# A change to a kernel

A Trainium2 kernel in raw Bass. Each change is traced through the code before it is run; then its result is given, and at the end why.

## The inputs

From the reference program:

~~~python
D_MODEL = 2048
BATCH = 1
SEQ = 256
DEPTH = 1
GRID_W = 64
MIX_WIDTH = D_MODEL
NA_WIDTH = D_MODEL // 4
NA_HEAD_DIM = 64
NA_HEADS = NA_WIDTH // NA_HEAD_DIM
NA_WIN_ROWS = 8
NA_WIN_COLS = 16
RW_WIDTH = 3 * D_MODEL // 8
RW_HEAD_DIM = 64
RW_HEADS = RW_WIDTH // RW_HEAD_DIM
DECAY_LORA = 64
ICLR_LORA = 64
GATE_LORA = 128
RET_WIDTH = MIX_WIDTH - NA_WIDTH - RW_WIDTH
RET_HEAD_DIM = 128
RET_HEADS = RET_WIDTH // RET_HEAD_DIM
RET_CHUNK = 128
NA_IN_COLS = 3 * NA_WIDTH
RW_IN_COLS = 3 * RW_WIDTH + 2 * DECAY_LORA + 2 * ICLR_LORA + GATE_LORA
RET_IN_COLS = 4 * RET_WIDTH
IN_COLS = NA_IN_COLS + RW_IN_COLS + RET_IN_COLS
D_FF = 4 * D_MODEL
NORM_EPS = 1e-6
LNX_EPS = 64e-5
kernel_name = 'hybrid_natten_rwkv7_retention_encoder'
_drawn_inputs = setup_inputs
def setup_inputs(seed: int = 0) -> dict:
    key = jax.random.key(seed)
    ks = jax.random.split(key, 24)
    f32 = jnp.float32
    def nrm(k, shape, scale):
        return jax.random.normal(k, shape, f32) * scale
    def gain(k, shape, base=1.0):
        return base + 0.05 * jax.random.normal(k, shape, f32)
    return {
        'x': nrm(ks[0], (BATCH, SEQ, D_MODEL), 1.0),
        'pre_mix_g': gain(ks[1], (DEPTH, D_MODEL)),
        'w_in': nrm(ks[2], (DEPTH, D_MODEL, IN_COLS), D_MODEL ** -0.5),
        'na_rpb': nrm(ks[3], (DEPTH, NA_HEADS, 2 * NA_WIN_ROWS - 1, 2 * NA_WIN_COLS - 1), 0.5),
        'rw_mu_prev': jax.random.uniform(ks[4], (DEPTH, RW_IN_COLS), f32, 0.0, 0.5),
        'rw_mu_next': jax.random.uniform(ks[5], (DEPTH, RW_IN_COLS), f32, 0.0, 0.5),
        'rw_w0': jax.random.uniform(ks[6], (DEPTH, 2, RW_WIDTH), f32, -4.0, 1.0),
        'rw_w2': nrm(ks[7], (DEPTH, 2, DECAY_LORA, RW_WIDTH), 0.5 * DECAY_LORA ** -0.5),
        'rw_a0': nrm(ks[8], (DEPTH, 2, RW_WIDTH), 0.5),
        'rw_a2': nrm(ks[9], (DEPTH, 2, ICLR_LORA, RW_WIDTH), 0.5 * ICLR_LORA ** -0.5),
        'rw_k_k': gain(ks[10], (DEPTH, RW_WIDTH), 0.85),
        'rw_k_a': gain(ks[11], (DEPTH, RW_WIDTH), 1.0),
        'rw_r_k': nrm(ks[12], (DEPTH, RW_HEADS, RW_HEAD_DIM), 0.1),
        'rw_g2': nrm(ks[13], (DEPTH, GATE_LORA, RW_WIDTH), GATE_LORA ** -0.5),
        'rw_lnx_g': gain(ks[14], (DEPTH, RW_WIDTH)),
        'rw_lnx_b': nrm(ks[15], (DEPTH, RW_WIDTH), 0.02),
        'w_out': nrm(ks[16], (DEPTH, MIX_WIDTH, D_MODEL), MIX_WIDTH ** -0.5),
        'post_mix_g': gain(ks[17], (DEPTH, D_MODEL)),
        'pre_mlp_g': gain(ks[18], (DEPTH, D_MODEL)),
        'w_up': nrm(ks[19], (DEPTH, D_MODEL, D_FF), D_MODEL ** -0.5),
        'w_down': nrm(ks[20], (DEPTH, D_FF, D_MODEL), D_FF ** -0.5),
        'post_mlp_g': gain(ks[21], (DEPTH, D_MODEL)),
    }
def setup_inputs(seed=0):
    import zlib
    import numpy as np
    out = dict(_drawn_inputs(seed))
    spreads = {}
    factors = {'rw_w2': 2.84, 'rw_k_k': 4.04, 'rw_lnx_b': 5.356}
    for name, (base, spread) in spreads.items():
        noise = np.random.default_rng([zlib.crc32(name.encode()), seed]).standard_normal(out[name].shape)
        drawn = base * np.exp(spread * noise) if base else spread * noise
        out[name] = __import__('jax').numpy.asarray(drawn.astype(out[name].dtype))
    for name, factor in factors.items():
        out[name] = (out[name] * factor).astype(out[name].dtype)
    return out
~~~

## The kernel

This version passes the check below. Parts that the changes do not touch are left out, as marked.

~~~python
from contextlib import ExitStack
import math
import numpy as np
import concourse.bass as bass
from concourse import mybir
ALU = mybir.AluOpType
ACT = mybir.ActivationFunctionType
F32 = mybir.dt.float32
F32R = mybir.dt.float32r
AX_X = mybir.AxisListType.X
ds = bass.ds
P = 128
T = 256
TT = T // P
D = 2048
KT = D // P
NA_W, RW_W, RET_W = D // 4, 3 * D // 8, 3 * D // 8
NA_HEADS, NA_HD = NA_W // 64, 64
GRID_W, ROWS, WIN = 64, T // 64, 16
NA_T, RW_CT, RET_CT = 3 * NA_W // P, RW_W // P, RET_W // P
RW_T = 3 * RW_CT + 3
RET_T = 4 * RET_CT
W_IN_T = NA_T + RW_T + RET_T
FF = 4 * D
FF_T = FF // P
C = 64
NC = T // C
LEVELS = [2, 4, 8, 16, 32]
EPS, LNX_EPS = 1e-6, 64e-5
# ... lines 30 to 33 left out
OUT_FIRST = W_IN_T
UP_FIRST = OUT_FIRST + KT
# ... lines 36 to 93 left out
def layer(nc, x, pre_mix_g, w_in, na_rpb, rw_mu_prev, rw_mu_next, rw_w0, rw_w2, rw_a0, rw_a2, rw_k_k, rw_k_a,
          rw_r_k, rw_g2, rw_lnx_g, rw_lnx_b, w_out, post_mix_g, pre_mlp_g, w_up, w_down, post_mlp_g,
          cst_d, decay_d, out):
    with ExitStack() as ctx:
# ... lines 98 to 110 left out
        small = sb("small", [P, 256])
        ARENA = 23680
        arena = sb("arena", [P, ARENA])
        psum = ctx.enter_context(nc.psum_tensor("psum", [P, 8, 512], F32))
        bank = [psum[:, b] for b in range(8)]
# ... lines 116 to 143 left out
        L = a0_ + 7680
        x_in = cut(L, TT, D)
        x_n = cut(L + 4096, TT, D)
# ... lines 147 to 155 left out
        e_exc = cut(L + 768, T)
        e_inv = cut(L + 1024, T)
        kd = cut(L + 1280, 2, T)
        bn = cut(L + 1792, T)
# ... lines 160 to 162 left out
        bk = cut(L + 2304, 2, NC, 3 * C)
# ... lines 164 to 167 left out
        ar, bms, az, bkt, uv, ec = [], [], [], [], [], []
# ... lines 169 to 179 left out
        znr = cut(0, NA_T + RET_T, T)
# ... lines 181 to 185 left out
        W_ = L + 6400
        v_na = cut(W_, TT, NA_W)
        q_s = cut(W_ + 1024, T)
# ... lines 189 to 193 left out
        silu_s = cut(9216, RET_CT, T)
# ... lines 195 to 198 left out
        junk = cut(W_ + 3968, TT, P)
        y_f = cut(W_, RET_CT, T)
        u = cut(0, FF_T, T)
        x1 = cut(16384, TT, D)
        gains = cut(20480, D)
        relu_t = cut(22528, 2, 512)
# ... lines 205 to 217 stand in the diff
            "bias_ready", "vna_done", "vna_ready", "k_copied", "q_ready", "sc_done", "mx_ready", "p_ready", "rinv_ready",
# ... lines 219 to 227 stand in the diff
            quads = count // 4
            for n in range(begun, 2):
                convert(first + n, 0)
            with eng.Fori(0, quads - 1) as i:
                for pair in range(2):
                    convert(first + 2 * pair + 2, i)
                    convert(first + 2 * pair + 3, i)
                    if drain:
                        drain(pair, i)
            rest = [first + n for n in range(4 * quads - 2, count)]
            pairs = list(range(2 * quads - 2, (count + 1) // 2))
            while rest or pairs:
                for n in rest[:2]:
                    convert(n, 0)
                rest = rest[2:]
                if then and len(pairs) == 1:
                    then()
                if pairs and drain:
                    drain(pairs[0], 0)
                pairs = pairs[1:]
# ... lines 248 to 253 left out
        def stand(eng, name, value, passed):
            eng.wait_ge(s[name], value)
            eng.sem_inc(s[passed], 1)
        def tile_of(view, i):
            return view[:, ds(i, 1), :].rearrange("p a t -> p (a t)")
# ... lines 259 to 278 left out
        def mixers(eng, turn):
            with eng.Fori(0, NA_T // 3 - 1) as i:
                turn(i, True, True)
            turn(NA_T // 3 - 1, True)
            for i in range(NA_T // 3, RET_CT):
                turn(i, False)
        def chunks(view):
            return view.rearrange("p (c t) -> p c t", t=C)
# ... lines 287 to 293 stand in the diff
                            ("kk", rw_k_k), ("ka", rw_k_a), ("rk", rw_r_k.rearrange("l h c -> l (h c)")),
                            ("lg", rw_lnx_g), ("lb", rw_lnx_b)):
                a, b = VEC[name]
                sp.dma_start(vstage[a:b, :], v.rearrange("l (t p) -> (l t) p", p=P)).then_inc(s["vec_in"], 16)
            def fetch(c, i, src, wait=True):
                if wait:
                    sp.wait_ge(s["lo_done"], 4 * i + c - RAW + 1)
                dst = raw[:, c % RAW, :]
                if len(src.shape) == 3:
                    dst = dst.rearrange("p (k c) -> p k c", k=KT)
                sp.dma_start(dst, src).then_inc(raw_in[c % RAW], 16)
# ... lines 305 to 312 left out
            for n in range(RAW):
                fetch(n, 0, columns(w_in_v, NA_T + n), wait=False)
# ... lines 315 to 318 left out
            sp.wait_ge(s["z_ready"], 2 * RW_CT)
            sp.wait_ge(s["y_added"], 2 * RW_CT - 2)
# ... lines 321 to 323 left out
            sp.wait_ge(s["y_rw_ready"], 1)
            for i in range(ROWS):
                half = GRID_W * (i % 2)
                for r in range(ROWS):
                    src = bass.AP(tensor=na_rpb.tensor, offset=(r - i + 7) * 31 + WIN - 1 - (GRID_W - 1),
                                  ap=[[1, GRID_W], [15 * 31, NA_HEADS], [1, GRID_W]])
                    dst = bias[half:half + GRID_W, :, i // 2, r * GRID_W:(r + 1) * GRID_W]
                    sp.dma_start(dst, src).then_inc(s["bias_in"], 16)
            sp.dma_start(flip, decay_d[:, RET_CT * 3 * P:]).then_inc(s["flip_in"], 16)
            sp.dma_start(decay.rearrange("p h x -> p (h x)"), decay_d[:, 0:RET_CT * 3 * P]).then_inc(s["decay_in"], 16)
# ... lines 334 to 339 left out
            sp.wait_ge(s["y_na_lo"], NA_T // 3)
            sp.wait_ge(s["y_lo"], RW_CT + RET_CT)
            sp.dma_start(x1, x[0].rearrange("(t p) d -> p t d", p=P)).then_inc(s["x_again"], 16)
            sp.dma_start(gains, post_mix_g.broadcast_to([P, D])).then_inc(s["gain_in"], 16)
# ... lines 344 to 346 left out
            sp.wait_ge(s["x1_ready"], TT)
            sp.dma_start(gains, post_mlp_g.broadcast_to([P, D])).then_inc(s["gain_in"], 16)
# ... lines 349 to 351 left out
            for t in range(TT):
                sp.wait_ge(s["o_ready"], t + 1)
                sp.dma_start(out[0, t * P:(t + 1) * P, :], o_sb[:, t]).then_inc(s["out_written"], 16)
            sp.wait_ge(s["out_written"], 16 * TT)
        @block.gpsimd
        def _(pool):
# ... lines 358 to 360 left out
            for _ in range(2):
                pool.sem_inc(s["relu_free"], 1)
            pool.wait_ge(s["h_lo"], KT)
            pool.dma_start(w2s, rw_w2.rearrange("l d r c -> (l d r) c")).then_inc(s["lora_in"], 16)
            pool.dma_start(a2s, rw_a2.rearrange("l d r c -> (l d r) c")).then_inc(s["lora_in"], 16)
            pool.wait_ge(s["lora_free"], 2 * RW_CT)
            pool.wait_ge(s["kk_ready"], 1)
            def tilde(t, p):
                def bonus_and_keys():
                    k_i = tile_of(zk, t)
                    for d in range(2):
                        stand(pool, "kd_scaled", 2 * t + (d + 1), "pool_passed")
                        pool.tensor_tensor(kd[:, d], kd[:, d], k_i, ALU.mult).then_inc(s["pool_step"], 1)
                        stand(pool, "tilde_ready", 2 * t + d, "pool_passed")
                        pool.tensor_tensor(bn, tile_of(kkn, t), tile_of(rate[:, d], t), ALU.mult).then_inc(
                            s["kb_ready"], 1)
                    pool.wait_ge(s["pool_step"], 2 * t + 2)
                    stand(pool, "vb_done", t, "pool_passed")
                    pool.tensor_tensor(tmp, kd[:, 0], kd[:, 1], ALU.add).then_inc(s["kd_summed"], 1)
                    pool.tensor_copy(vst, tile_of(zv, t)).then_inc(s["v_copied"], 1)
# ... lines 381 to 394 left out
            def gate_weights():
                pool.wait_ge(s["kb_ready"], 2 * RW_CT)
                pool.dma_start(g2s, rw_g2[0]).then_inc(s["g2_in"], 16)
            rw_tiles(pool, tilde, products, level, chunk, closing=[gate_weights])
            pool.wait_ge(s["bias_in"], 16 * ROWS * ROWS)
            win = const("win").unsqueeze(1).broadcast_to([P, TT * ROWS, GRID_W])
            for h in range(NA_HEADS):
                b_h = bias[:, h].rearrange("p t (r c) -> p (t r) c", c=GRID_W)
                pool.tensor_tensor(b_h, b_h, win, ALU.add).then_inc(s["bias_ready"], 1)
            pool.wait_ge(s["bank_free"], RW_PAIRS + NR_PAIRS)
            def copy_k(i):
                pool.tensor_copy(k_s, tile_of(znr, i + NA_T // 3)).then_inc(s["k_copied"], 1)
            def turn(i, attend, more=False):
                pool.wait_ge(s["y_lo"], RW_CT)
# ... lines 409 to 413 left out
                pool.tensor_copy(v_cp, tile_of(znr, i + (NA_T + 2 * RET_CT))).then_inc(s["rot_in"], 1)
                if more:
                    stand(pool, "sc_done", i + 1, "pool_passed")
# ... lines 417 to 419 left out
            with pool.Fori(0, UP_PAIRS // 2) as i:
                for k in range(2):
                    pool.wait_ge(s["bank_free"], i * 2 + (RW_PAIRS + NR_PAIRS + k + 1))
                    dst = u[:, ds(i * 4 + 2 * k, 2), :].rearrange("p a t -> p (a t)")
                    pool.tensor_tensor(dst, relu_t[:, k], relu_t[:, k], ALU.mult).then_inc(s["relu_free"], 1)
        @block.vector
        def _(dve):
            step = [0]
            def nxt(ins):
# ... lines 429 to 440 stand in the diff
            dve.wait_ge(s["vec_ready"], 1)
            nxt(dve.tensor_scalar(small[:, 64:64 + RW_T], vect("mup"), -1.0, 1.0, ALU.mult, ALU.add))
            dve.tensor_tensor(small[:, 64:64 + RW_T], small[:, 64:64 + RW_T], vect("mun"), ALU.subtract).then_inc(
                s["coef_ready"], 1)
            dve.tensor_scalar(small[:, 32:32 + RW_CT], vect("ka"), -1.0, 1.0, ALU.mult, ALU.add)
            dve.tensor_scalar(small[:, 48:48 + RW_CT], vect("kk"), -1.0, None, ALU.mult).then_inc(s["coef_ready"], 1)
# ... lines 447 to 452 left out
            def lo(c, i):
                dve.wait_ge(s["hi_done"], 4 * i + c + 1)
                if not (isinstance(i, int) and 4 * i + c < 2):
                    dve.wait_ge(s["gemm_done"], 4 * i + c - 1)
                dve.tensor_tensor(w_lo[:, c % 2], raw[:, c % RAW], w_hi[:, c % 2].bitcast(F32),
                                  ALU.subtract).then_inc(s["lo_done"], 1)
            def shift(k, i):
                n = 2 if not (isinstance(i, int) and 2 * i + k == RW_PAIRS - 1) else 1
                dve.wait_ge(s["bank_free"], 2 * i + k + 1)
# ... lines 462 to 473 left out
            dve.wait_ge(s["pad_free"], 2 + RW_PAIRS)
# ... lines 475 to 488 left out
            def transposed(dst, src, d, name):
                half = slice(d * NC, (d + 1) * NC)
                dve.transpose(dst[:, half].rearrange("p n t -> p (n t)"), src[:, half].rearrange("p n t -> p (n t)")).then_inc(
                    s[name], 1)
            def tilde(t, p):
                kk_i, r_i = tile_of(kkn, t), tile_of(zr, t)
                def sums(d):
                    s_i = tile_of(sig_w[:, d], t)
                    dve.wait_ge(s["exp_ready"], 6 * t + 3 * d)
                    dve.tensor_tensor_scan(cs, keep, s_i, 0.0, ALU.mult, ALU.add).then_inc(s["cum_ready"], 1)
                    dve.wait_ge(s["cum_ready"], 5 * t + (2 * d + 1))
                    if d == 0:
                        dve.tensor_tensor(ce, cs, s_i, ALU.subtract).then_inc(s["cum_ready"], 1)
                    else:
                        dve.tensor_tensor(chunks(ce), chunks(cs)[:, :, C - 1:C].broadcast_to([P, NC, C]), chunks(cs),
                                          ALU.subtract).then_inc(s["cum_ready"], 1)
                        dve.wait_ge(s["cum_ready"], 5 * t + 4)
                        dve.tensor_tensor(cs, ce, s_i, ALU.add).then_inc(s["cum_ready"], 1)
                def queries(d):
                    dve.wait_ge(s["exp_ready"], 6 * t + (3 * d + 3))
                    last_t = C - 1 if d == 0 else 0
                    dve.tensor_copy(ec[p][:, d], chunks(e_inc)[:, :, last_t])
# ... lines 511 to 524 stand in the diff
                dve.wait_ge(s["z_ready"], 2 * t)
                dve.wait_ge(s["kd_summed"], t + 1)
                dve.scalar_tensor_tensor(tmp, tmp, vect("rk")[:, ds(t, 1)], r_i, ALU.mult, ALU.mult).then_inc(
                    s["bonus_in"], 1)
                for d in range(2):
                    dve.wait_ge(s["bm_done"], 2 * t + (d + 1))
                    for e in range(2):
                        dve.tensor_tensor(bms[p][:, (2 * d + e) * NC:(2 * d + e + 1) * NC],
                                          bank[4 + 2 * d + e].rearrange("p (c t) -> p c t", t=P),
                                          bm_mask[:, d, e].unsqueeze(1).broadcast_to([P, NC, P]),
                                          ALU.mult).then_inc(s["bm_ready"], 1)
                    run(first[d:d + 1])
                for d in range(2):
                    dve.wait_ge(s["bm_ready"], 4 * t + (2 * d + 2))
# ... lines 539 to 543 left out
                    last.then_inc(s["p0_ready"], 1)
                for d in range(2):
                    dve.wait_ge(s["p0_ready"], 2 * t + (d + 1))
                    dve.tensor_tensor(zt[:, d * NC:(d + 1) * NC], p1s[:, d * NC:(d + 1) * NC],
                                      eye.unsqueeze(1).broadcast_to([P, NC, C]), ALU.add).then_inc(s["zt_ready"], 1)
                    dve.wait_ge(s["zt_ready"], 10 * t + (d + 1))
# ... lines 550 to 552 left out
                dve.wait_ge(s["vb_done"], t + 1)
                uv_d = uv[p].rearrange("p (d c) e v -> p d c e v", d=2)
                v_ps = bank[2][:, 0:T].rearrange("p (c v) -> p c v", v=C)
                for d in range(2):
                    dve.tensor_copy(uv_d[C:P, d, :, 0, :], v_ps[C:P])
                    dve.tensor_copy(uv_d[0:C, d, :, 1, :], v_ps[0:C]).then_inc(s["vb_ready"], 1)
                dve.tensor_tensor(r_i, bank[2][:, T:2 * T], v_i, ALU.mult).then_inc(s["vb_ready"], 1)
                run(second[2:])
            def level(t, p, n, pieces, ahead):
# ... lines 562 to 569 left out
                for d in range(2):
# ... lines 571 to 573 left out
                    if n < len(LEVELS) - 1:
                        dve.tensor_tensor(zd[:, half], q_ps, zd[:, half], ALU.add).then_inc(s["zd_ready"], 1)
                        dve.wait_ge(s["zd_ready"], 10 * t + (2 * (n + 1) + d + 1))
                        transposed(zt, zd, d, "zt_ready")
                    else:
                        dve.tensor_tensor(az[p][:, half], q_ps, zt[:, half], ALU.add).then_inc(s["z_ready"], 1)
                    run(pieces[2 + d:3 + d])
                run(ahead[1:])
            def chunk(b, q, n):
# ... lines 583 to 606 left out
                def add_y():
# ... lines 608 to 614 left out
                    dve.tensor_tensor(y_i[C:P, order], gy[0][C:P], y_i[C:P, order], ALU.add).then_inc(s["y_added"], 1)
                return g, u, new_state, add_y
            def norm_steps(tiles, count):
# ... lines 618 to 622 left out
                def sums():
# ... lines 624 to 632 left out
                def mean_square():
                    dve.tensor_scalar(rstd, rstd, 1.0 / C, LNX_EPS, ALU.mult, ALU.add).then_inc(s["ln_ms"], 1)
                def scale():
                    dve.wait_ge(s["ln_root"], count)
                    nxt(dve.reciprocal(rstd, rstd))
                    dve.tensor_tensor(y, y, rstd.unsqueeze(2).broadcast_to(wide), ALU.mult).then_inc(s["ln_ready"], 1)
                return [sums, centre, squares, variance, mean_square, scale]
# ... lines 640 to 642 left out
            lo(RW_T, 0)
            lo(RW_T + 1, 0)
            for t in range(RW_CT):
                dve.wait_ge(s["yt_done"], t // 2 + 1)
                nxt(dve.tensor_scalar(y_rw[:, t], yt_bank[t // 2][:, (t % 2) * T:(t % 2 + 1) * T],
                                      vect("lg")[:, t:t + 1], vect("lb")[:, t:t + 1], ALU.mult, ALU.add))
            nxt(dve.tensor_tensor(y_rw, y_rw, zr, ALU.add))
# ... lines 650 to 655 stand in the diff
                                  ALU.subtract).then_inc(s["y_lo"], 1)
            dve.wait_ge(s["silu_sig"], 1)
# ... lines 658 to 666 stand in the diff
                dve.tensor_reduce(top.rearrange("p (e t) -> p e t", e=2), scores, AX_X, ALU.max).then_inc(
                    s["dve_step"], 1)
                dve.wait_ge(s["dve_step"], i + (base + 1))
                dve.tensor_scalar(top, top, -1.0, None, ALU.mult).then_inc(s["mx_ready"], 1)
            def turn(i, attend, more=False):
                if more:
                    scale_q(i + 1)
# ... lines 674 to 680 left out
                dve.tensor_tensor(qk, qk, qk_cos, ALU.add).then_inc(s["qk_ready"], 1)
                if not attend:
                    lo(OUT_FIRST + i - NA_T // 3, 0)
                if attend:
                    dve.wait_ge(s["p_ready"], 4 * i + 4)
                    dve.reciprocal(small[:, 168:172], small[:, 164:168]).then_inc(s["rinv_ready"], 1)
# ... lines 687 to 690 left out
                dve.wait_ge(s["decay_in"], 16)
# ... lines 692 to 695 left out
                    last = dve.tensor_tensor(sts[:, m], bank[1][:, m * T:(m + 1) * T],
                                             dec_i[:, P - m * P:P - m * P + T], ALU.mult)
                last.then_inc(s["st_ready"], 1)
                if more:
                    maxima(i + 1)
                if attend:
# ... lines 702 to 708 stand in the diff
            ss = small[:, 176:176 + RET_CT * TT]
            dve.wait_ge(s["ro_ready"], 3 * RET_CT)
            dve.tensor_scalar(ss, ss, 1.0 / P, EPS, ALU.mult, ALU.add).then_inc(s["ret_ms"], 1)
            dve.wait_ge(s["ret_root"], 1)
            dve.reciprocal(ss, ss).then_inc(s["ret_rs"], 1)
            dve.wait_ge(s["ret_rs"], 1)
            o_flat = o_all.rearrange("p h t v -> p (h t) v")
            dve.tensor_tensor(o_flat, o_flat, ss.unsqueeze(2).broadcast_to([P, RET_CT * TT, P]), ALU.mult).then_inc(
                s["on_ready"], 1)
            dve.wait_ge(s["silu_ready"], 1)
            for h in range(RET_CT):
                dve.wait_ge(s["ont_done"], h + 1)
                dve.tensor_tensor(y_f[:, h], bank[2 + h][:, 0:T], znr[:, NA_T + 3 * RET_CT + h],
                                  ALU.mult).then_inc(s["yf_ready"], 1)
            for h in range(RET_CT):
                k = (NA_W + RW_W) // P + h
                dve.wait_ge(s["y_ret_hi"], h + 1)
                dve.tensor_tensor(act_lo[:, k], y_f[:, h], act_hi[:, k].bitcast(F32),
                                  ALU.subtract).then_inc(s["y_lo"], 1)
# ... lines 728 to 730 left out
            def mean_of(part, name, count):
                dve.wait_ge(s[name], count)
                dve.tensor_scalar(part, part, 1.0 / D, EPS, ALU.mult, ALU.add).then_inc(s["yms_done"], 1)
            def inverse_of(part, count):
                dve.wait_ge(s["yroot_done"], count)
                dve.reciprocal(part, part).then_inc(s["yrs_done"], 1)
                dve.wait_ge(s["yrs_done"], count)
            def add_normed(dst, to, stage, name):
                mean_of(rs[:, 0:1], "yss_done", TT * (stage // 2) + 1)
                for t in range(TT):
# ... lines 741 to 743 left out
                    if t == 0:
                        mean_of(rs[:, 1:2], "yss_done", TT * (stage // 2) + 2)
                    dve.tensor_tensor(dst[:, t], x1[:, t], to[:, t], ALU.add).then_inc(s[name], 1)
            dve.wait_ge(s["x_again"], 16)
            dve.wait_ge(s["gain_in"], 16)
            add_normed(x1, y_sb, 0, "x1_ready")
            for t in range(TT):
# ... lines 751 to 759 stand in the diff
                dve.tensor_tensor(u_lo[:, c % U_RING], tile_of(u, 4 * i + m), u_hi[:, c % U_RING].bitcast(F32),
                                  ALU.subtract).then_inc(s["ulo_done"], 1)
                lo(c, i)
            stream(dve, DOWN_FIRST, FF_T, lo_down)
            dve.wait_ge(s["gain_in"], 32)
# ... lines 765 to 777 stand in the diff
                    act.wait_ge(s["xt_done"], gain[1] + k + 1)
                    act.activation(act_hi[:, k], bank[2 + k % 6][:, 0:T], ACT.Copy,
                                   scale=vect(gain[0])[:, k:k + 1]).then_inc(s["h_hi"], 1)
            def hi(c, i):
                raw_landed(act, c, i)
# ... lines 783 to 790 stand in the diff
                n = 2 if not (isinstance(i, int) and 2 * i + k == RW_PAIRS - 1) else 1
                act.wait_ge(s["gemm_done"], 4 * i + 2 * k + n)
                act.wait_ge(s["pad_free"], 2 * i + k + 1)
                ps = bank[k % 2][:, 0:n * T]
                act.activation(zpad[:, k % 2, 0:n, 1:T + 1], ps.rearrange("p (a t) -> p a t", a=n), ACT.Copy)
                for j in range(n):
                    ct = 4 * i + 2 * k + j
# ... lines 798 to 804 stand in the diff
            for n, (dst, bias_name) in enumerate(((sig_w, "w0"), (rate, "a0"))):
                for d in range(2):
                    for t in range(RW_CT):
                        f = (n * 2 + d) * (RW_CT // 2) + t // 2
                        if f == 3 and t % 2 == 0:
                            for k in range(3):
                                act.wait_ge(s["kk_summed"], k + 1)
                                act.activation(kk_ss[:, 2 * k:2 * k + 2].rearrange("p a t -> p (a t)"), bank[5 + k],
                                               ACT.Sqrt).then_inc(s["kk_root"], 1)
                        if t % 2 == 0:
                            act.wait_ge(s["lora_done"], f + 1)
                        last = act.activation(dst[:, d, t], bank[2 + f % 6][:, (t % 2) * T:(t % 2 + 1) * T], ACT.Sigmoid,
# ... lines 817 to 821 left out
            def tilde(t, p):
                def decays(d):
                    if d == 0:
                        stand(act, "kd_summed", t, "act_passed")
                        stand(act, "tilde_ready", 2 * t, "act_passed")
                        for e in range(2):
                            act.activation(kd[:, e], tile_of(rate[:, e], t), ACT.Identity, bias=small[:, ds(t + 32, 1)],
                                           scale=vect("ka")[:, ds(t, 1)]).then_inc(s["kd_scaled"], 1)
                    act.wait_ge(s["cum_ready"], 5 * t + (3 * d + 2))
                    if d == 1:
                        act.wait_ge(s["tilde_ready"], 2 * t + 1)
# ... lines 833 to 839 stand in the diff
                for e in range(2):
                    act.activation(bkt[p][:, e], bank[4 + e].rearrange("p (n k) -> p n k", k=C), ACT.Copy).then_inc(
                        s["bkt_ready"], 1)
                run(first[2:])
                run(second)
# ... lines 845 to 847 left out
            def chunk(b, q, n):
                gy = [bank[e][:, 0:2 * C].rearrange("p (d v) -> p d v", d=2) for e in range(2)]
                both = slice(n, 2 * NC - n, 2 * NC - 1 - 2 * n)
                def g():
                    act.wait_ge(s["gy_done"], 4 * b + (n + 1))
                    act.activation(gs[0:C], gy[0][0:C], ACT.Copy).then_inc(s["g_low"], 1)
                def u():
                    act.wait_ge(s["u_done"], 4 * b + (n + 1))
                    act.activation(uv[q][0:C, both, 0], bank[3][0:C, 0:2 * C].rearrange("p (d v) -> p d v", d=2),
                                   ACT.Copy).then_inc(s["u_low"], 1)
                def y():
# ... lines 859 to 864 left out
                    act.activation(y_i[C:P, order], gy[0][C:P], ACT.Copy).then_inc(s["y_copied"], 1)
                return g, u, y
            rstd = small[:, 128:128 + RW_CT * NC]
            def root(tiles, count):
                act.wait_ge(s["ln_ms"], count)
                part = rstd[:, tiles.start * NC:tiles.stop * NC]
                act.activation(part, part, ACT.Sqrt).then_inc(s["ln_root"], 1)
            def take_gate(n):
                act.wait_ge(s["gate_done"], n + 1)
                act.activation(gate[:, 2 * n:2 * n + 2].rearrange("p a t -> p (a t)"), gate_bank[n], ACT.Copy).then_inc(
# ... lines 875 to 879 left out
            hi(RW_T, 0)
            hi(RW_T + 1, 0)
            def to_znr(k, i):
                act.wait_ge(s["y_rw_ready"], 1)
                act.wait_ge(s["gemm_done"], 4 * i + (RW_T + 2 * k + 2))
                act.activation(znr[:, ds(4 * i + 2 * k, 2), :].rearrange("p a t -> p (a t)"), bank[(k + RW_PAIRS) % 2],
# ... lines 886 to 895 stand in the diff
            def turn(i, attend, more=False):
                if attend:
                    act.wait_ge(s["mx_ready"], i + 1)
                    for e in range(2):
                        for t in range(TT):
                            n = 2 * e + t
                            act.activation(sx[:, e, t], scores[:, e, t], ACT.Exp, bias=small[:, 160 + n:161 + n],
                                           accum_out=small[:, 164 + n:165 + n]).then_inc(s["p_ready"], 1)
                act.wait_ge(s["vt_done"], i + 1)
                act.wait_ge(s["ro_done"], i)
                act.activation(v_tok, bank[7][:, 0:T].rearrange("p (t v) -> p t v", t=TT), ACT.Copy).then_inc(
                    s["v_tok_ready"], 1)
                if not attend:
                    hi(OUT_FIRST + i - NA_T // 3, 0)
                if attend:
                    act.wait_ge(s["rinv_ready"], i + 1)
                    act.wait_ge(s["o_done"], i + 1)
                    for e in range(2):
                        for t in range(TT):
                            n = 2 * e + t
                            act.activation(yq[:, t, e * C:(e + 1) * C], bank[6][:, (2 * t + e) * C:(2 * t + e + 1) * C],
                                           ACT.Copy, scale=small[:, 168 + n:169 + n]).then_inc(s["yq_ready"], 1)
                act.wait_ge(s["ro_done"], i + 1)
                act.wait_ge(s["ro_ready"], 3 * i)
                act.activation(o_all[:, ds(i, 1)].rearrange("p a t v -> p (a t v)"), bank[7][:, T:2 * T],
                               ACT.Copy).then_inc(s["ro_ready"], 1)
                for t in range(TT):
                    act.activation(junk[:, t], bank[7][:, T + t * P:T + (t + 1) * P], ACT.Square,
                                   accum_out=small[:, ds(2 * i + (176 + t), 1)]).then_inc(s["ro_ready"], 1)
                if attend:
                    act.wait_ge(s["yqt_done"], i + 1)
                    act.activation(tile_of(act_hi, i), bank[6][:, T:2 * T], ACT.Copy).then_inc(s["y_na_hi"], 1)
# ... lines 928 to 930 left out
            act.activation(ss, ss, ACT.Sqrt).then_inc(s["ret_root"], 1)
            for h in range(RET_CT):
                act.wait_ge(s["yf_ready"], h + 1)
                act.activation(act_hi[:, (NA_W + RW_W) // P + h], y_f[:, h], ACT.Copy).then_inc(s["y_ret_hi"], 1)
            stream(act, OUT_FIRST, KT, hi, begun=2)
            def out_sums(k, stage):
                for t in range(TT):
# ... lines 938 to 941 left out
                    act.activation(y_sb[:, t], psum[:, 4 * t:4 * t + 4].rearrange("p b n -> p (b n)"), ACT.Square,
                                   accum_out=small[:, 192 + t:193 + t]).then_inc(s["yss_done"], 1)
                    root_of(small[:, 192 + t:193 + t], TT * stage + t + 1)
            def root_of(part, count):
                act.wait_ge(s["yms_done"], count)
                act.activation(part, part, ACT.Sqrt).then_inc(s["yroot_done"], 1)
# ... lines 948 to 950 left out
            for t in range(TT):
                act.wait_ge(s["x1_ready"], t + 1)
                act.activation(y_sb[:, t], x1[:, t], ACT.Square, accum_out=small[:, 208 + t:209 + t]).then_inc(
# ... lines 954 to 956 left out
            def to_relu(k, i):
                act.wait_ge(s["gemm_done"], 4 * i + (UP_FIRST + 2 * k + 2))
                act.wait_ge(s["relu_free"], 2 * i + k + 1)
                act.activation(relu_t[:, k % 2], bank[(k + RW_PAIRS + NR_PAIRS) % 2], ACT.Relu).then_inc(
                    s["bank_free"], 1)
            def hi_down(c, i):
                m = c - DOWN_FIRST
                act.wait_ge(s["gemm_done"], 4 * i + c - (U_RING - 1))
                act.activation(u_hi[:, c % U_RING], tile_of(u, 4 * i + m), ACT.Copy).then_inc(s["uhi_done"], 1)
                hi(c, i)
            stream(act, UP_FIRST, FF_T, hi, to_relu, begun=2, then=lambda: hi_down(DOWN_FIRST, 0))
            act.wait_ge(s["relu_free"], 2 + UP_PAIRS)
# ... lines 969 to 971 left out
        def _(pe):
# ... lines 973 to 981 left out
            pe.wait_ge(s["consts_in"], 16)
            pe.wait_ge(s["vec_in"], 16 * len(VEC))
# ... lines 984 to 990 left out
            def columns(c, i, k, pairs, wait=True):
                split_ready(c, i)
                q = pairs + k // 2
                if k % 2 == 0 and wait:
                    pe.wait_ge(s["bank_free"], 2 * i + q - 1)
# ... lines 996 to 1010 left out
            pe.wait_ge(s["lora_in"], 32)
# ... lines 1012 to 1030 left out
            pe.wait_ge(s["bank_free"], RW_PAIRS)
            def tilde(t, p):
                return ()
            def products(t, p, first, second):
                stand(pe, "z_ready", 2 * t, "pe_passed")
                for d in range(2):
# ... lines 1037 to 1042 stand in the diff
                    last.then_inc(s["bm_done"], 1)
                    run(first[d:d + 1])
                stand(pe, "bm_ready", 4 * t + 2, "pe_passed")
                for d in range(2):
                    for e in range(2):
                        h = slice(e * C, e * C + C)
                        for c in range(NC):
                            last = pe.transpose(bank[4 + e][:, (d * NC + c) * C:(d * NC + c + 1) * C],
                                                bk[h, d, c, e * C:e * C + P], ident[h, h])
                last.then_inc(s["bkt_done"], 1)
                run(first[2:])
                stand(pe, "v_copied", t + 1, "pe_passed")
                stand(pe, "bonus_in", t + 1, "pe_passed")
                stand(pe, "vb_ready", 3 * t, "pe_passed")
# ... lines 1057 to 1063 left out
                last.then_inc(s["vb_done"], 1)
# ... lines 1065 to 1149 left out
            def gate_products(n):
                pe.wait_ge(s["g2_in"], 16)
# ... lines 1152 to 1173 left out
            for k in range(2):
                columns(RW_T + k, 0, k, RW_PAIRS)
            for k in range(2, 4):
                columns(RW_T + k, 0, k, RW_PAIRS)
            with pe.Fori(0, (NA_T + RET_T) // 4 - 1) as i:
                for k in range(4):
                    columns(RW_T + 4 + k, i, k + 4, RW_PAIRS)
# ... lines 1181 to 1190 stand in the diff
                pe.wait_ge(s["k_copied"], i + 1)
                pe.wait_ge(s["q_ready"], i + 1)
                for e in range(2):
                    h = slice(e * C, e * C + C)
                    pe.matmul(bank[2 + e], flip, bias[:, ds(i * 2 + e, 1), :, :].rearrange("p h t k -> p (h t k)"),
                              start=True, stop=False)
                    for t in range(TT):
                        last = pe.matmul(bank[2 + e][:, t * T:(t + 1) * T], q_s[h, t * P:(t + 1) * P], k_s[h, :],
                                         start=False, stop=t == TT - 1)
                last.then_inc(s["sc_done"], 1)
            def turn(i, attend, more=False):
                pe.wait_ge(s["qk_ready"], 2 * i)
                for n in range(2):
                    last = pe.matmul(bank[0][:, n * T:(n + 1) * T], turn_pairs, tile_of(znr, i + (NA_T + n * RET_CT)),
# ... lines 1205 to 1229 left out
                if attend:
                    pe.wait_ge(s["pt_ready"], 2 * i + 2)
                    pe.wait_ge(s["y_na_lo"], i)
                    for t in range(TT):
                        for e in range(2):
                            for kt in range(TT):
                                last = pe.matmul(bank[6][:, (2 * t + e) * C:(2 * t + e + 1) * C], pts[:, e, kt, t],
                                                 v_na[:, kt, ds(i * P + e * C, C)], start=kt == 0, stop=kt == TT - 1)
# ... lines 1238 to 1242 left out
                        last = pe.matmul(bank[7][:, T + t * P:T + (t + 1) * P], sts[:, m, t * P:(t + 1) * P], v_tok[:, m],
                                         start=m == 0, stop=m == TT - 1)
                last.then_inc(s["ro_done"], 1)
                if attend:
                    pe.wait_ge(s["yq_ready"], 4 * i + 4)
                    for t in range(TT):
# ... lines 1249 to 1254 stand in the diff
                for t in range(TT):
                    last = pe.transpose(bank[2 + h][:, t * P:(t + 1) * P], o_all[:, h, t], ident)
                last.then_inc(s["ont_done"], 1)
            def rows(c, i, lhs_hi, lhs_lo, first=False, final=False):
                split_ready(c, i)
# ... lines 1260 to 1269 left out
            pe.wait_ge(s["y_lo"], RW_CT + RET_CT)
# ... lines 1271 to 1277 left out
            pe.wait_ge(s["bank_free"], RW_PAIRS + NR_PAIRS + UP_PAIRS)
            def down(c, i, **ends):
                m = c - DOWN_FIRST
                pe.wait_ge(s["uhi_done"], 4 * i + m + 1)
                pe.wait_ge(s["ulo_done"], 4 * i + m + 1)
# ... lines 1283 to 1292 left out
def kernel(**inputs):
# ... lines 1294 to 1296 left out
    tables, decays = constants()
# ... lines 1298 to 1304 left out
~~~

## The check

Each version is built for the chip and then run in the instruction-level simulator with its race detector on. The run must end, and the outputs must be finite and agree with the reference within bounds. A version can fail by a data race, a semaphore race, a deadlock, NaN or inf, wrong values, a read of memory that it has not written, or a refusal by the build. The simulator fills memory that was never written with NaN and refuses most reads of bytes that still belong to an earlier tile. The race detector takes semaphore waits and drains, with what follows from them, as order. Queue order serves between TensorE's matmuls and transposes, except in the row-tile case below; on another engine it does not order a compute instruction's write after an earlier compute instruction's read, whatever the distance. It also counts as data races, when nothing orders them, two engines on one PSUM bank and 32-partition quadrant, reads included; two matmuls from different row tiles of one tiling mode into one bank and quadrant; and two Pool instructions in which different Q7 cores both read or both write the same 16 partitions, the cores being counted from each operand's start partition. A wait on an engine's compute instruction covers its earlier compute instructions. Most reads of SBUF or PSUM bytes last written under another tensor's name are refused, padding included.

## Change 1, to the kernel above

~~~diff
--- before.py
+++ after.py
@@ -205,13 +205,13 @@
         o_sb = cut(0, TT, D)
         y_sb = cut(0, TT, D)
         s = {n: sem(n) for n in (
-            "x_in", "consts_in", "vec_in", "lora_in", "g2_in", "bias_in", "flip_in", "decay_in", "gain_in", "x_again", "out_written",
+            "x_in", "x_in_next", "consts_in", "vec_in", "lora_in", "g2_in", "bias_in", "flip_in", "decay_in", "gain_in", "x_again", "out_written",
             "ss_done", "ms_done", "sq_done", "rs_done", "xn_ready", "xt_done", "h_hi", "h_lo",
             "vec_t", "vec_ready", "coef_ready",
             "hi_done", "lo_done", "gemm_done", "bank_free", "pad_free", "zs_ready",
             "lora_done", "lora_free", "kk_raw", "wd_ready", "half_done", "kk_sqd", "kk_summed", "kk_root", "kk_ready",
-            "cum_ready", "exp_ready", "kb_ready", "bonus_in", "kd_scaled", "kd_summed", "pool_passed", "act_passed", "v_copied", "tilde_ready", "bm_done",
-            "bkt_done", "vb_done", "bm_ready", "bkt_ready", "vb_ready", "zd_ready", "t_done", "zt_ready", "p0_ready", "pe_passed",
+            "cum_ready", "exp_ready", "kb_ready", "bonus_in", "kd_scaled", "kd_summed", "pool_passed", "act_passed", "v_copied", "tilde_ready", "again_ready", "bm_done",
+            "bkt_done", "vb_done", "bm_ready", "bkt_ready", "vb_ready", "zd_ready", "zt_ready", "p0_ready", "pe_passed",
             "p1_done", "v_part", "p1_ready", "q_done", "z_ready", "gy_done", "g_low", "g_high", "u_done", "u_low", "u_high",
             "s_done", "s_ready", "dec_ready", "y_done", "y_copied", "y_added",
             "ln_ms", "ln_root", "ln_ready", "gate_done", "gate_ready", "yt_done", "y_rw_ready",
@@ -219,9 +219,9 @@
             "pt_done", "pt_ready", "o_done", "yq_ready", "yqt_done", "y_na_hi", "y_na_lo",
             "silu_sig", "silu_ready", "rot_in", "rot_done", "qk_ready", "vt_done", "v_tok_ready", "st_done", "st_ready",
             "ro_done", "ro_ready", "ret_ms", "ret_root", "ret_rs", "on_ready", "ont_done", "yf_ready", "y_ret_hi",
-            "y_rw_hi", "y_lo", "out_acc", "yss_done", "yms_done", "yroot_done", "yrs_done", "x1_ready", "hss_done",
-            "relu_free", "uhi_done", "ulo_done", "down_done", "o_ready",
-            "act_step", "dve_step", "pool_step")}
+            "y_rw_hi", "y_lo", "yss_done", "yms_done", "yroot_done", "yrs_done", "x1_ready", "hss_done",
+            "relu_free", "uhi_done", "ulo_done", "o_ready",
+            "dve_step", "pool_step")}
         raw_in = [sem(f"raw_in{r}") for r in range(RAW)]
         block = ctx.enter_context(nc.Block())
         def stream(eng, first, count, convert, drain=None, begun=0, then=None):
@@ -287,7 +287,8 @@
         RW_PAIRS, NR_PAIRS, UP_PAIRS = (RW_T + 1) // 2, (NA_T + RET_T) // 2, FF_T // 2
         @block.sync
         def _(sp):
-            sp.dma_start(x_in, x[0].rearrange("(t p) d -> p t d", p=P)).then_inc(s["x_in"], 16)
+            for t in range(TT):
+                sp.dma_start(x_in[:, t], x[0, t * P:(t + 1) * P]).then_inc(s[("x_in", "x_in_next")[t]], 16)
             sp.dma_start(cst[:], cst_d).then_inc(s["consts_in"], 16)
             for name, v in (("g1", pre_mix_g), ("g2", pre_mlp_g), ("mup", rw_mu_prev), ("mun", rw_mu_next),
                             ("w0", rw_w0.rearrange("l d c -> l (d c)")), ("a0", rw_a0.rearrange("l d c -> l (d c)")),
@@ -429,12 +430,13 @@
                 link(dve, step, "dve_step", ins)
             dve.memset(zpad[:, 0], 0.0).then_inc(s["pad_free"], 1)
             dve.memset(zpad[:, 1], 0.0).then_inc(s["pad_free"], 1)
-            dve.wait_ge(s["ss_done"], TT)
-            dve.tensor_scalar(small[:, 2:4], small[:, 0:2], 1.0 / D, EPS, ALU.mult, ALU.add).then_inc(s["ms_done"], 1)
-            dve.wait_ge(s["sq_done"], 1)
-            dve.reciprocal(small[:, 6:8], small[:, 4:6]).then_inc(s["rs_done"], 1)
-            dve.wait_ge(s["rs_done"], 1)
             for t in range(TT):
+                dve.wait_ge(s["ss_done"], t + 1)
+                dve.tensor_scalar(small[:, 2 + t:3 + t], small[:, t:t + 1], 1.0 / D, EPS, ALU.mult, ALU.add).then_inc(
+                    s["ms_done"], 1)
+                dve.wait_ge(s["sq_done"], t + 1)
+                dve.reciprocal(small[:, 6 + t:7 + t], small[:, 4 + t:5 + t]).then_inc(s["rs_done"], 1)
+                dve.wait_ge(s["rs_done"], t + 1)
                 dve.tensor_scalar(x_n[:, t], x_in[:, t], small[:, 6 + t:7 + t], None, ALU.mult).then_inc(s["xn_ready"], 1)
             dve.wait_ge(s["vec_t"], 1)
             dve.tensor_copy(vec[:], bank[1][:, 0:VEC_N]).then_inc(s["vec_ready"], 1)
@@ -511,14 +513,12 @@
                     a_ = ar[p][:, d]
                     dve.tensor_tensor(a_[:, :, 0:C], chunks(kk_i), chunks(e_exc), ALU.mult)
                     dve.tensor_tensor(a_[:, :, C:2 * C], chunks(r_i), chunks(e_inc), ALU.mult)
-                    dve.tensor_tensor(a_[C:P, :, 2 * C:3 * C], chunks(kk_i)[C:P], chunks(e_exc)[C:P], ALU.mult)
                 def keys(d):
                     dve.wait_ge(s["kb_ready"], 2 * t + (d + 1))
                     k_ = bk[:, d]
                     dve.scalar_tensor_tensor(k_[:, :, 0:C], chunks(bn), -1.0, chunks(e_inv), ALU.mult, ALU.mult)
-                    dve.tensor_tensor(k_[:, :, C:2 * C], chunks(kd[:, d]), chunks(e_inv), ALU.mult)
-                    dve.scalar_tensor_tensor(k_[C:P, :, 2 * C:3 * C], chunks(bn)[C:P], -1.0, chunks(e_inv)[C:P],
-                                             ALU.mult, ALU.mult).then_inc(s["tilde_ready"], 1)
+                    dve.tensor_tensor(k_[:, :, C:2 * C], chunks(kd[:, d]), chunks(e_inv), ALU.mult).then_inc(
+                        s["tilde_ready"], 1)
                 return [lambda d=d, part=part: part(d) for d in range(2) for part in (sums, queries, keys)]
             def products(t, p, first, second):
                 r_i, v_i = tile_of(zr, t), tile_of(zv, t)
@@ -650,6 +650,11 @@
             dve.wait_ge(s["gate_ready"], 3)
             dve.tensor_tensor(y_rw, y_rw, gate, ALU.mult).then_inc(s["y_rw_ready"], 1)
             stream(dve, RW_T, NA_T + RET_T, lo, begun=2)
+            def scale_q(i):
+                dve.wait_ge(s["sc_done"], i)
+                dve.tensor_scalar(q_s, tile_of(znr, i), NA_HD ** -0.5, None, ALU.mult).then_inc(s["q_ready"], 1)
+            dve.wait_ge(s["bank_free"], RW_PAIRS + NR_PAIRS)
+            scale_q(0)
             for k in range(RW_CT):
                 dve.wait_ge(s["y_rw_hi"], k + 1)
                 dve.tensor_tensor(act_lo[:, NA_T // 3 + k], y_rw[:, k], act_hi[:, NA_T // 3 + k].bitcast(F32),
@@ -658,9 +663,6 @@
             g_all = znr[:, NA_T + 3 * RET_CT:NA_T + 4 * RET_CT]
             dve.tensor_tensor(g_all, g_all, silu_s, ALU.mult).then_inc(s["silu_ready"], 1)
             base = step[0]
-            def scale_q(i):
-                dve.wait_ge(s["sc_done"], i)
-                dve.tensor_scalar(q_s, tile_of(znr, i), NA_HD ** -0.5, None, ALU.mult).then_inc(s["q_ready"], 1)
             def maxima(i):
                 dve.wait_ge(s["sc_done"], i + 1)
                 top = small[:, 160:164]
@@ -702,7 +704,6 @@
                     dve.wait_ge(s["y_na_hi"], i + 1)
                     dve.tensor_tensor(tile_of(act_lo, i), bank[6][:, T:2 * T], tile_of(act_hi, i).bitcast(F32),
                                       ALU.subtract).then_inc(s["y_na_lo"], 1)
-            scale_q(0)
             maxima(0)
             mixers(dve, turn)
             step[0] = base + NA_T // 3
@@ -751,9 +752,8 @@
                 mean_of(h2[:, t:t + 1], "hss_done", t + 1)
                 inverse_of(h2[:, t:t + 1], TT + t + 1)
                 dve.tensor_scalar(y_sb[:, t], x1[:, t], h2[:, t:t + 1], None, ALU.mult).then_inc(s["xn_ready"], 1)
-            lo(UP_FIRST + 1, 0)
             split_h(("g2", KT))
-            stream(dve, UP_FIRST, FF_T, lo, begun=2)
+            stream(dve, UP_FIRST, FF_T, lo, begun=1)
             def lo_down(c, i):
                 m = c - DOWN_FIRST
                 dve.wait_ge(s["uhi_done"], 4 * i + m + 1)
@@ -765,13 +765,11 @@
             add_normed(o_sb, o_sb, 2, "o_ready")
         @block.scalar
         def _(act):
-            def norm_sums(src, junk_, sums, name, waits):
-                for t in range(TT):
-                    act.wait_ge(*waits(t))
-                    act.activation(junk_[:, t], src[:, t], ACT.Square, accum_out=sums[:, t:t + 1]).then_inc(s[name], 1)
-            norm_sums(x_in, x_n, small[:, 0:2], "ss_done", lambda t: (s["x_in"], 16))
-            act.wait_ge(s["ms_done"], 1)
-            act.activation(small[:, 4:6], small[:, 2:4], ACT.Sqrt).then_inc(s["sq_done"], 1)
+            for t in range(TT):
+                act.wait_ge(s[("x_in", "x_in_next")[t]], 16)
+                act.activation(x_n[:, t], x_in[:, t], ACT.Square, accum_out=small[:, t:t + 1]).then_inc(s["ss_done"], 1)
+                act.wait_ge(s["ms_done"], t + 1)
+                act.activation(small[:, 4 + t:5 + t], small[:, 2 + t:3 + t], ACT.Sqrt).then_inc(s["sq_done"], 1)
             act.wait_ge(s["vec_ready"], 1)
             def split_h(gain):
                 for k in range(KT):
@@ -783,8 +781,6 @@
                 if not (isinstance(i, int) and 4 * i + c < 2):
                     act.wait_ge(s["gemm_done"], 4 * i + c - 1)
                 act.activation(w_hi[:, c % 2], raw[:, c % RAW], ACT.Copy).then_inc(s["hi_done"], 1)
-            hi(0, 0)
-            hi(1, 0)
             split_h(("g1", 0))
             act.wait_ge(s["coef_ready"], 2)
             def to_zs(k, i):
@@ -798,7 +794,7 @@
                     last = act.activation(zs[:, ds(ct, 1), :].rearrange("p a t -> p (a t)"), ps[:, j * T:(j + 1) * T],
                                           ACT.Copy, scale=small[:, ds(ct + 64, 1)])
                 last.then_inc(s["bank_free"], 1)
-            stream(act, 0, RW_T, hi, to_zs, begun=2)
+            stream(act, 0, RW_T, hi, to_zs)
             act.wait_ge(s["pad_free"], 2 + RW_PAIRS)
             act.activation(z_wd, z_wd, ACT.Tanh).then_inc(s["wd_ready"], 1)
             act.activation(z_gd, z_gd, ACT.Sigmoid)
@@ -833,7 +829,13 @@
                     act.activation(e_inc, cs, ACT.Exp, scale=-DECAY).then_inc(s["exp_ready"], 1)
                     act.activation(e_exc, ce, ACT.Exp, scale=-DECAY).then_inc(s["exp_ready"], 1)
                     act.activation(e_inv, cs, ACT.Exp, scale=DECAY).then_inc(s["exp_ready"], 1)
-                return [lambda: decays(0), lambda: None, lambda: decays(1)]
+                def again(d):
+                    act.wait_ge(s["tilde_ready"], 2 * t + (d + 1))
+                    for v in (ar[p][:, d], bk[:, d]):
+                        last = act.activation(v[C:P, :, 2 * C:3 * C], v[C:P, :, 0:C], ACT.Copy)
+                    last.then_inc(s["again_ready"], 1)
+                return [lambda: decays(0), lambda: None, lambda: again(0), lambda: decays(1), lambda: None,
+                        lambda: again(1)]
             def products(t, p, first, second):
                 run(first[:2])
                 act.wait_ge(s["bkt_done"], t + 1)
@@ -886,10 +888,10 @@
                                ACT.Copy).then_inc(s["bank_free"], 1)
             stream(act, RW_T, NA_T + RET_T, hi, to_znr, begun=2)
             act.wait_ge(s["bank_free"], RW_PAIRS + NR_PAIRS)
-            act.activation(silu_s, znr[:, NA_T + 3 * RET_CT:NA_T + 4 * RET_CT], ACT.Sigmoid).then_inc(s["silu_sig"], 1)
             for t in range(TT):
                 act.wait_ge(s["vna_done"], t + 1)
-                act.activation(v_na[:, t], bank[2 + t], ACT.Copy).then_inc(s["vna_ready"], 1)
+                act.activation(v_na[:, t], bank[4 + t], ACT.Copy).then_inc(s["vna_ready"], 1)
+            act.activation(silu_s, znr[:, NA_T + 3 * RET_CT:NA_T + 4 * RET_CT], ACT.Sigmoid).then_inc(s["silu_sig"], 1)
             for t in range(RW_CT):
                 act.activation(act_hi[:, NA_T // 3 + t], y_rw[:, t], ACT.Copy).then_inc(s["y_rw_hi"], 1)
             act.wait_ge(s["silu_ready"], 1)
@@ -1037,6 +1039,8 @@
                     stand(pe, "tilde_ready", 2 * t + (d + 1), "pe_passed")
                     for e in range(2):
                         h = slice(e * C, e * C + C)
+                        if e == 1:
+                            stand(pe, "again_ready", 2 * t + (d + 1), "pe_passed")
                         for c in range(NC):
                             last = pe.matmul(bank[4 + 2 * d + e][:, c * P:(c + 1) * P], bk[h, d, c, e * C:e * C + P],
                                              ar[p][h, d, c, e * C:e * C + P], start=True, stop=True)
@@ -1181,10 +1185,9 @@
             pe.wait_ge(s["bank_free"], RW_PAIRS + NR_PAIRS)
             for t in range(TT):
                 for n in range(NA_W // P):
-                    last = pe.transpose(bank[2 + t][:, n * P:(n + 1) * P], znr[:, 2 * NA_W // P + n, t * P:(t + 1) * P],
+                    last = pe.transpose(bank[4 + t][:, n * P:(n + 1) * P], znr[:, 2 * NA_W // P + n, t * P:(t + 1) * P],
                                         ident)
                 last.then_inc(s["vna_done"], 1)
-            pe.wait_ge(s["vna_ready"], TT)
             pe.wait_ge(s["bias_ready"], NA_HEADS)
             pe.wait_ge(s["flip_in"], 16)
             def attention_scores(i):
@@ -1249,6 +1252,7 @@
                         last = pe.transpose(bank[6][:, T + t * P:T + (t + 1) * P], yq[:, t], ident)
                     last.then_inc(s["yqt_done"], 1)
             attention_scores(0)
+            pe.wait_ge(s["vna_ready"], TT)
             mixers(pe, turn)
             pe.wait_ge(s["on_ready"], 1)
             for h in range(RET_CT):
~~~

### Trace

1. Hunks in order.
- Names: adds `x_in_next`, `again_ready`; drops `t_done`, `out_acc`, `down_done`, `act_step`.
- SP: `x_in` loads as two DMAs, one semaphore each.
- DVE norm: statistics per `t`, in columns `small[2+t]`, `small[4+t]`, `small[6+t]`.
- DVE tilde: third 64-column block of `ar` and `bk` no longer written; `tilde_ready` moves to the second `k_` write.
- DVE: `scale_q(0)` moves up behind a `bank_free` wait.
- DVE up: `lo(UP_FIRST + 1, 0)` moves behind `split_h`, `begun=1`.
- ACT norm: per `t`.
- ACT: `hi(0)`, `hi(1)` move behind `split_h`.
- ACT: `again(d)` writes the third blocks; the piece list grows from 3 to 6.
- ACT: `v_na` read from banks 4, 5; sigmoid after it.
- PE: waits `again_ready` before `e == 1`; v transposes go to banks 4, 5; `vna_ready` wait goes behind `attention_scores(0)`.

2. Names. No printed line uses a dropped name after the change. `norm_sums` goes too, and the later square sums (`hss_done`, `yss_done`) are written out without it. Uses in left-out lines cannot be judged.

3. Input norm, t=0. ACT waits `x_in`≥16, squares into `x_n[:, 0]` with its sum in `small[0]`, ss_done=1. DVE waits 1, writes `small[2]`, ms_done=1. ACT waits 1, writes `small[4]`, sq_done=1. DVE takes the reciprocal into `small[6]`, waits rs_done≥1, then overwrites `x_n[:, 0]`. That overwrite follows ACT's write through ss_done. At t=1 every threshold is 2 and every column differs. `x_in_next` has a single DMA adding 16, so no other transfer can fill its count. DVE's read of `x_in[:, 1]` follows the DMA through ACT's wait and ss_done≥2. The same-engine reciprocal-to-scalar read keeps its wait, which the Trainium skill's VectorE page demands. Ordered.

4. First conversions. `stream(act, 0, RW_T, hi, to_zs)` with `begun=0` calls `hi(0,0)` and `hi(1,0)` first, then the loop starts at `first + 2`: no tile is lost or doubled. Can DVE block on `hi_done`≥1 before its own split, while ACT's split needs DVE's `h_lo`? DVE's call order lies in left-out lines 447 to 452 and 462 to 473. `lo` is defined only after the first of those spans, so a `split_h` call there precedes any `lo`. Nothing printed makes a cycle.

5. Up projection. `begun=1` runs `range(1, 2)`, so exactly `lo(UP_FIRST + 1, 0)`. The old pairing of that call with `begun=2` implies `lo(UP_FIRST)` earlier. ACT's `split_h` and PE's transposes do not wait on this `lo`; ACT's `hi(UP_FIRST + 2)` needs `gemm_done` of the first up tile, which comes after both. No cycle.

6. Values in `again`. The old code formed `kk*e_exc` on partitions 64 to 127 into columns 128:192, which equals columns 0:64 there; the `bk` expression likewise. The copy moves [64, 4, 64] blocks between identical partitions in SBUF, legal for ScalarE. Copy sits in every activation set, so no table is missing. The values agree.

7. Read after write in `again`. It waits `tilde_ready`≥2t+d+1. For t=0, d=0 that is 1, raised by the second `k_` write; a wait on it covers the earlier `a_` and first `k_` writes. PE reads the third block only for `e == 1` (columns 64:192, partitions 64:128); for `e == 0` columns 0:128 suffice. The new `stand` comes before the `e == 1` matmuls with 2t+d+1. Each `again` adds one to `again_ready`, after both copies. The later `bkt` transposes follow both d stands on PE, and so do chunk reads of `ar`. No unwritten byte is read.

8. Write after read there. At t+1, ACT rewrites `bk` columns 128:192 after `bkt_done`≥t+1 in its own `products`, and that PE transpose covers the earlier matmuls. For `ar[p]`, ACT writes behind `tilde_ready`, hence behind whatever ordered DVE's own former third-block write; the order follows through. Does DVE overwrite columns 0:64 while ACT is still copying them? DVE waits `bm_done`≥2t+d+1, and PE's incrementing matmul stands behind `again_ready`≥2t+d+1. Closed for `bk` at t+1 and for `ar` later still.

9. Moved `tilde_ready`. ACT's `decays(1)` overwrites `e_exc` and `e_inv`, and Pool overwrites `bn`, after it. The last DVE readers of all three are at or before the incrementing instruction. Covered.

10. Six pieces. How `rw_tiles` slices is left out. DVE's list is sums, queries, keys, twice; ACT's new list matches it index by index. `decays(1)` now shares index 3 with `sums(1)`, which it waits on; `again(0)` shares index 2 with `keys(0)`, and `decays(1)` already waited for that same count. `queries(1)` at index 4 needs `exp_ready` 6t+6 from index 3. `again(1)` waits `keys(1)`, whose inputs are `exp_ready` and Pool's `kb_ready`, and Pool needs only `kd_scaled` and the earlier `tilde_ready`. No cycle appears. `pe_passed` has no printed waiter, so extra increments are harmless there.

11. `scale_q(0)`. It waits `bank_free`≥29 (11 + 18), by which time every `znr` tile is written, so its read is valid; `sc_done`≥0 is trivial and q_ready becomes 1 as before. `q_s` is at W_+1024 to W_+1280. Could those bytes still be `y_rw`, which ACT and DVE read afterwards? Its cut is left out. The printed Pool wait on `y_lo` comes before the turn's buffers, such as `v_cp`, which suggests those overlay it rather than `q_s`, but this is not provable. DVE's older gate and norm reads precede `y_rw_ready`, then `to_znr`, then `bank_free`, so they are ordered.

12. Banks. v transposes fill 4 and 5, ACT reads 4 and 5 after `vna_done`; PE meanwhile writes 2 and 3, different banks. Former readers of 2 to 5 end before `bank_free` 29, which ACT raises and PE awaits. `maxima(0)` reads the scores after `sc_done`. PE reuses other banks and reads `v_na` only in `mixers`, behind `vna_ready`≥2. PE's scores need q_ready and k_copied, neither of which needs `vna_ready`. Sigmoid still precedes `silu_sig`, and `v_na` needs only `vna_done`, so ACT does not stall in a circle.

13. Weighing. No certain fault is found. Possible ones rest on unprinted lines: the slicing of pieces and DVE's first `lo` (deadlock), and the place of `y_rw` (race). The riskiest new access is ACT's third-block copy against the next DVE write of its source; `stand(pe, "again_ready", ...)` followed by `bm_done` closes it. The forecast is a pass.

Verdict before the run: it passes the check (chance of passing: 77 in 100).

### Result

The version passed the check.

## Why change 1 passed

A near version failed with a data race:

~~~text
PsumBankConflict: PSUM bank conflict (core 0): Activation READ(psum) and the earlier PE WRITE(psum) both use PSUM bank 2, partitions 0-31, and nothing orders them: the earlier instruction is PE instruction #4569 and engine Activation is only synchronized with PE instructions through #4564.
Prior Instruction I-6282 :  PE Matmult wait:S[q_ready]>=1 out=[dt.float32@psum_set+1024:[[4096, 128], [1, 512]]] in=[dt.float32@arena_set+13056:[[23680, 128], [1, 512]], dt.float32@arena_set+23296:[[23680, 128], [1, 128]]] start_tensor_calc=True stop_tensor_calc=False tile_size=(128, 128) tile_position=(0, 0) 
[cut]
~~~

From that version to this one (the hunks that bear on the fault; 2 others are left out):

~~~diff
--- before.py
+++ after.py
@@ -891,5 +891,5 @@
             for t in range(TT):
                 act.wait_ge(s["vna_done"], t + 1)
-                act.activation(v_na[:, t], bank[2 + t], ACT.Copy).then_inc(s["vna_ready"], 1)
+                act.activation(v_na[:, t], bank[4 + t], ACT.Copy).then_inc(s["vna_ready"], 1)
             act.activation(silu_s, znr[:, NA_T + 3 * RET_CT:NA_T + 4 * RET_CT], ACT.Sigmoid).then_inc(s["silu_sig"], 1)
             for t in range(RW_CT):
@@ -1186,5 +1186,5 @@
             for t in range(TT):
                 for n in range(NA_W // P):
-                    last = pe.transpose(bank[2 + t][:, n * P:(n + 1) * P], znr[:, 2 * NA_W // P + n, t * P:(t + 1) * P],
+                    last = pe.transpose(bank[4 + t][:, n * P:(n + 1) * P], znr[:, 2 * NA_W // P + n, t * P:(t + 1) * P],
                                         ident)
                 last.then_inc(s["vna_done"], 1)
~~~

The easiest place to break was the move of `pe.wait_ge(s["vna_ready"], TT)` behind `attention_scores(0)`. Before the change that wait kept PE from writing the scores until ACT had copied `v_na` out of PSUM. With the wait moved, PE goes straight from the v transposes to `pe.matmul(bank[2 + e], flip, ...)`, ordered after `q_ready`, `k_copied`, `bias_ready` and `flip_in`. None of these follows from ACT's copy.

The version holds because the transposes now fill `bank[4 + t]` and ACT reads `bank[4 + t]`, while the scores fill banks 2 and 3. The later wait still stands before `mixers(pe, turn)`.

The near version had the moved wait but kept `bank[2 + t]` on both sides. Its message names a PE matmul waiting `q_ready>=1` with output at element 1024, which is bank 2 at 512 per bank: the first score matmul. The Activation read of bank 2 is likely the `v_na` copy for t = 0. ACT being synchronized through #4564 fits a wait on the fourth transpose of t = 0; four more for t = 1 then put the score matmul at #4569.

The deciding rule is in the message and the check's text: two engines on one PSUM bank and 32-partition quadrant with nothing ordering them. The PSUM page of the Trainium skill gives the same hazard for the chip; neither version was run there.

The trace in hindsight. The forecast was right. Step 12 decided it: v in banks 4 and 5, scores in 2 and 3, `vna_ready`≥2 before `mixers`. It did not say that the moved wait had been the protection for banks 2 and 3, and step 13 ranked the third-block copy as riskiest; the near run shows the bank choice to be a place where a small difference fails.

One slip, in step 3: "At t=1 every threshold is 2"; the wait on `x_in_next` is 16, as the step's own next sentences use.

Steps 4, 5, 10 and 11 rested partly on left-out lines. The pass settles, for the simulator, their doubts about DVE's first `lo`, the slicing of pieces, and `q_s` against `y_rw`.

To carry over. When a PE wait for another engine's PSUM copy is moved past new matmuls, check that those matmuls write other banks or other 32-partition quadrants than the copy reads, or that another wait orders them.
